# A change to a kernel

A Trainium2 kernel in raw Bass. Each change is traced through the code before it is run; then its result is given, and at the end why.

## The inputs

From the reference program:

~~~python
D_MODEL = 1024
BATCH = 1
SEQ = 1024
DEPTH = 1
N_META = 16
DA_HEADS = 8
DA_HEAD_DIM = 64
DA_VDIM = 2 * DA_HEAD_DIM
DA_WIDTH = DA_HEADS * DA_VDIM
RET_HEADS = 4
RET_QK_DIM = D_MODEL // RET_HEADS
RET_V_DIM = 2 * D_MODEL // RET_HEADS
RET_WIDTH = RET_HEADS * RET_V_DIM
RET_CHUNK = 128
Q_BLOCK = 128
D_FF = 4 * D_MODEL
NORM_EPS = 1e-6
SPLITS = (
    DA_HEADS * 2 * DA_HEAD_DIM,
    DA_HEADS * 2 * DA_HEAD_DIM,
    DA_WIDTH,
    RET_HEADS * RET_QK_DIM,
    RET_HEADS * RET_QK_DIM,
    RET_WIDTH,
    RET_WIDTH,
    D_MODEL,
    D_MODEL,
)
D_IN = sum(SPLITS)
SPLIT_POINTS = tuple(int(c) for c in np.cumsum(SPLITS)[:-1])
kernel_name = "hybrid_diffattn_retention_gated_block"
_drawn_inputs = setup_inputs
def setup_inputs(seed: int = 0) -> dict:
    key = jax.random.key(seed)
    ks = jax.random.split(key, 20)
    f = jnp.float32
    nrm = lambda k, shape, s: jax.random.normal(k, shape, f) * s
    return {
        "x": nrm(ks[0], (BATCH, SEQ, D_MODEL), 1.0),
        "meta_tokens": nrm(ks[1], (N_META, D_MODEL), 1.0),
        "norm_mix_g": 1.0 + nrm(ks[2], (DEPTH, D_MODEL), 0.02),
        "w_in": nrm(ks[3], (DEPTH, D_MODEL, D_IN), D_MODEL ** -0.5),
        "da_lambda_q1": nrm(ks[4], (DEPTH, DA_HEAD_DIM), 0.1),
        "da_lambda_k1": nrm(ks[5], (DEPTH, DA_HEAD_DIM), 0.1),
        "da_lambda_q2": nrm(ks[6], (DEPTH, DA_HEAD_DIM), 0.1),
        "da_lambda_k2": nrm(ks[7], (DEPTH, DA_HEAD_DIM), 0.1),
        "da_head_g": 1.0 + nrm(ks[8], (DEPTH, DA_VDIM), 0.02),
        "w_proj_da": nrm(ks[9], (DEPTH, DA_WIDTH, D_MODEL), DA_WIDTH ** -0.5),
        "w_proj_ret": nrm(ks[10], (DEPTH, RET_WIDTH, D_MODEL), RET_WIDTH ** -0.5),
        "w_out": nrm(ks[11], (DEPTH, D_MODEL, D_MODEL), D_MODEL ** -0.5),
        "norm_mlp_g": 1.0 + nrm(ks[12], (DEPTH, D_MODEL), 0.02),
        "w_up": nrm(ks[13], (DEPTH, D_MODEL, D_FF), D_MODEL ** -0.5),
        "w_down": nrm(ks[14], (DEPTH, D_FF, D_MODEL), D_FF ** -0.5),
        "final_norm_g": 1.0 + nrm(ks[15], (D_MODEL,), 0.02),
    }
def setup_inputs(seed=0):
    import zlib
    import numpy as np
    out = dict(_drawn_inputs(seed))
    spreads = {}
    factors = {'norm_mix_g': 2.803,
     'da_lambda_k1': 4.238,
     'da_lambda_q2': 4.444,
     'da_head_g': 6.464,
     'norm_mlp_g': 3.403,
     'final_norm_g': 2.849}
    for name, (base, spread) in spreads.items():
        noise = np.random.default_rng([zlib.crc32(name.encode()), seed]).standard_normal(out[name].shape)
        drawn = base * np.exp(spread * noise) if base else spread * noise
        out[name] = __import__('jax').numpy.asarray(drawn.astype(out[name].dtype))
    for name, factor in factors.items():
        out[name] = (out[name] * factor).astype(out[name].dtype)
    return out
~~~

## The kernel

This version passes the check below. Parts that the changes do not touch are left out, as marked.

~~~python
import math
from contextlib import ExitStack, contextmanager
import numpy as np
import concourse.bass as bass
from concourse import mybir
F32 = mybir.dt.float32
F32R = mybir.dt.float32r
I32 = mybir.dt.int32
ALU = mybir.AluOpType
ACT = mybir.ActivationFunctionType
AX_X = mybir.AxisListType.X
P = 128
D = 1024
KT = D // P
META = 16
SEQ = 1024
L = META + SEQ
TT = SEQ // P
PAD = P - META
LP = PAD + L
BANK = 512
HALF = SEQ // 2
EPS = 1e-6
MAP_ORIGIN = 16512
MAP_SIZE = 53200
DA_HEADS = 8
# ... lines 27 to 29 left out
MAP_ROWS = [slice(c * DH, (c + 1) * DH) for c in range(2)]
# ... lines 31 to 38 left out
KV_PARTS = [(0, META + 3 * P), (META + 3 * P, META + 6 * P), (META + 6 * P, L)]
KV_TILES = [(0, 4), (4, 7), (7, 9)]
Q_PARTS = [(META, META + HALF), (META + HALF, L)]
T_DA = 3 * DA_HEADS
# ... lines 43 to 68 left out
        before = {}
# ... lines 70 to 73 left out
                t.turn, t.per = turn, per[name]
            frozen = {k: t.n for k, t in self.of.items() if k not in per}
            yield turn
            for k, t in self.of.items():
                if k in before:
                    assert t.n - before[k] in (0, per[k]), (k, t.n - before[k], per[k])
                else:
                    assert t.n == frozen.get(k, 0), (k, t.n - frozen.get(k, 0), "missing")
        for name in per:
            t = self[name]
            t.turn = None
            t.n = before[name] + per[name] * turns
FIRST_SUMS = 1 + TT // 2
DA_TURN = {
# ... lines 88 to 94 stand in the diff
    "tr_full": 20, "tr_hi": 12, "tr_free0": 10, "tr_free1": 10, "sk_full": 9, "k_hi": 8,
    "k_ready": 8, "st_full": 8, "st_free": 8, "s_hi": 8, "s_ready": 8, "p_mul": 8, "p_hi": 8,
    "p_ready": 8, "o_full": 8, "o_sq": 8, "o_free": 8, "o_diag": 8, "ry_out0": 4, "ry_out1": 4,
    "g_out0": 4, "g_out1": 4, "dve": 96, "dec": 1,
}
MLP_TURN = {
    "w_split": 8, "w_used": 8, "proj_full": 24, "proj_free0": 12, "proj_free1": 12,
    "f_sq": 8, "f_hi": 8, "f_lo": 8,
}
SIGNALS = {
    "const_in": "ident, vecs or lamv is in", "table_in": "dist or decay is in",
    "meta_in": "meta tokens are in", **{f"x_in{j}": "token tile j is in" for j in range(TT)}, "raw_in0": "a weight tile is in", "raw_in1": "",
    "y_out0": "attention output is stored", "y_out1": "", "ry_out0": "retention output is stored",
    "ry_out1": "", "g_out0": "retention gate is stored", "g_out1": "",
# ... lines 109 to 124 left out
    "y_ready": "four query tiles are normalised",
    "dec": "this head's decay is in `dec`", "sk_full": "PE wrote scores and keys by token",
# ... lines 127 to 134 left out
    "gr_in": "raw gate tiles are back", "g_raw": "their sigmoid is there", "silu": "a gate's silu is there",
    "y_mul": "a retention tile is gated", "y_hi": "ScalarE rounded a branch's tile",
    "y_split": "its rest is there too", "mrg_hi": "ScalarE rounded half a tile of `acc`",
    "mrg_lo": "its rest is there too",
    "xt_in0": "transposed tokens are in", "xt_in1": "", "ht": "VectorE added them to the output's tile",
    "u2_hi": "ScalarE scaled and rounded the sum", "u2_lo": "its rest is there too",
    "f_sq": "VectorE squared the hidden features", "f_hi": "ScalarE rounded them",
    "f_lo": "their rest is there too", "fin": "a result tile is normalised",
}
def key_pieces(i):
    n = META + P * (i + 1)
    size = -(-n // -(-n // BANK) // META) * META
    return [(k, min(k + size, n)) for k in range(0, n, size)]
SC_PERIOD = 2 * 2 * sum(len(key_pieces(i)) for i in range(TT))
# ... lines 149 to 157 stand in the diff
    ctx = ExitStack()
    with ctx:
        ctx.enter_context(nc.sbuf_tensor("map", [P, MAP_SIZE], F32))
        def at(name, offset, shape, dtype=F32):
            size = int(np.prod(shape))
            assert offset + size <= MAP_SIZE, (name, offset + size)
            return nc.alloc_sbuf_tensor_at(name, [P, *shape], dtype, offset=MAP_ORIGIN + 4 * offset)
        class Area:
            def __init__(self, start):
                self.at = start
            def take(self, name, shape, dtype=F32):
                here = self.at
                self.at += (int(np.prod(shape)) + 7) // 8 * 8
                return at(name, here, shape, dtype)
        keep = Area(0)
        ident = keep.take("ident", [P])
# ... lines 174 to 186 left out
        ss = small[:, 0:9]
        rs = small[:, 9:18]
        ms = small[:, 18:27]
# ... lines 190 to 202 left out
        x_in = a.take("x_in", [TT, D])
        x_meta = a.take("x_meta", [D])
        junk0 = a.take("junk0", [D])
        diag0 = a.take("diag0", [TT, P])
        diag_m = a.take("diag_m", [P])
        junk_v = a.take("junk_v", [D])
        a = Area(work)
        qs = a.take("qs", [2, 2, SEQ], F32R)
        ks = a.take("ks", [2, 2, L], F32R)
        k_lo = a.take("k_lo", [2, L], F32R)
        v_da = a.take("v_da", [2, 9, 2, P], F32R)
        at_hi = a.take("at_hi", [9, P], F32R)
        at_lo = a.take("at_lo", [9, P], F32R)
        z = a.take("z", [2, 2, LP])
# ... lines 217 to 223 stand in the diff
        rq_hi = a.take("rq_hi", [DKT, SEQ], F32R)
        rq_lo = a.take("rq_lo", [DKT, SEQ], F32R)
        rk_hi = a.take("rk_hi", [DKT, LP], F32R)
        rk_lo = a.take("rk_lo", [DKT, LP], F32R)
        rv_hi = a.take("rv_hi", [9, RDV], F32R)
        rv_lo = a.take("rv_lo", [9, RDV], F32R)
        kt_hi = a.take("kt_hi", [RDK], F32R)
        kt_lo = a.take("kt_lo", [RDK], F32R)
        s_hi = a.take("s_hi", [DKT, RDV], F32R)
        s_lo = a.take("s_lo", [DKT, RDV], F32R)
        p_hi = a.take("p_hi", [P], F32R)
        p_lo = a.take("p_lo", [P], F32R)
        state = a.take("state", [DKT, RDV])
        p_f = a.take("p_f", [P])
# ... lines 238 to 269 left out
        psum = ctx.enter_context(nc.psum_tensor("psum", [P, 8, BANK], F32))
        PROJ, TR, SC, PV = 0, 2, 4, 7
        SK, ST, OUT = 4, 5, 7
        S = {name: ctx.enter_context(nc.semaphore(name)) for name in SIGNALS}
        block = ctx.enter_context(nc.Block())
        @block.sync
        def _(sp):
# ... lines 277 to 284 left out
        def _(pool):
# ... lines 286 to 316 left out
        def _(pe):
            seen = Tallies()
            turn = [0, 0, 0]
            def product(out, st_hi, st_lo, mv_hi, mv_lo, first, last):
                nc.tensor.matmul(out, st_hi, mv_hi, start=first, stop=False)
                nc.tensor.matmul(out, st_hi, mv_lo, start=False, stop=False)
                return nc.tensor.matmul(out, st_lo, mv_hi, start=False, stop=last)
# ... lines 324 to 341 left out
            def project(slot, mv_h, mv_l, part, first_use, between=None, at=KT // 2):
                c0, c1 = part
                b = take_proj()
                for k in range(KT):
# ... lines 346 to 348 left out
                    mm = nc.tensor.matmul(psum[:, b, 0:c1 - c0], w_hi[:, slot, cols], mv_h[:, k, c0:c1],
                                          start=k == 0, stop=False)
                    if first_use and k == 0:
                        mm.then_inc(S[first_use], 1)
                    nc.tensor.matmul(psum[:, b, 0:c1 - c0], w_hi[:, slot, cols], mv_l[:, k, c0:c1],
                                     start=False, stop=False)
                    mm = nc.tensor.matmul(psum[:, b, 0:c1 - c0], w_lo[:, slot, cols], mv_h[:, k, c0:c1],
                                          start=False, stop=k == KT - 1)
                mm.then_inc(S["proj_full"], 1)
# ... lines 358 to 367 left out
            for part in range(2):
                pe.wait_ge(S["diag"], part + 1)
                for m in range(KT):
                    b = norm_bank()
                    for j in range(4):
                        mm = nc.tensor.matmul(psum[:, b, j * P:(j + 1) * P],
                                              x_in[:, 4 * part + j, m * P:(m + 1) * P],
                                              diag0[:, 4 * part + j, :], start=True, stop=True)
                    mm.then_inc(S["n_full"], 1)
                if part == 0:
                    pe.wait_ge(S["diag_m"], 1)
                    b = norm_bank()
                    for m in range(KT):
                        mm = nc.tensor.matmul(psum[:, b, m * META:(m + 1) * META],
                                              x_meta[0:META, m * P:(m + 1) * P],
                                              diag_m[0:META, 0:META], start=True, stop=True)
                    mm.then_inc(S["n_full"], 1)
# ... lines 385 to 393 left out
            def da_values(part):
                last = (turn[0] - 2) % 2
                pe.wait_ge(S[f"proj_free{last}"], seen[f"proj_free{last}"].value())
                b = take_tr()
                for j, tok in enumerate(range(*KV_TILES[part])):
                    mm = nc.tensor.transpose(psum[:, b, j * P:(j + 1) * P],
                                             vt[:, tok * P:(tok + 1) * P], ident[:, :])
                mm.then_inc(S["tr_full"], 1)
# ... lines 402 to 408 left out
                    for k0, k1 in key_pieces(i):
                        bank, back = score_bank(turn[2])
                        turn[2] += 1
                        free = seen["sc_free"]
                        if free.n > back:
                            pe.wait_ge(S["sc_free"], free.value(back))
                        free.next()
                        out = psum[:, SC + bank, 0:k1 - k0]
                        nc.tensor.matmul(out, qs[:, p, c, q], ks[:, p, c, k0:k1], start=True, stop=False)
                        nc.tensor.matmul(out, qs[rows, p, c, q], k_lo[rows, p, k0:k1],
                                         start=False, stop=True).then_inc(S["sc_full"], 1)
            def da_turn_probs(s, g0, g1):
                b = take_tr()
                for j in range(g0, g1):
# ... lines 423 to 434 stand in the diff
                all_free("tr_free")
                free = seen["pv_free"]
                if free.n:
                    pe.wait_ge(S["pv_free"], free.value())
                free.next()
                for j in range(i + 2):
                    nc.tensor.matmul(psum[:, PV, 0:2 * P], at_hi[:, j, :], v_da[:, p, j, :, :],
                                     start=j == 0, stop=False)
                    mm = nc.tensor.matmul(psum[:, PV, 0:P], at_lo[:, j, :], v_da[:, p, j, 0, :],
                                          start=False, stop=j == i + 1)
                mm.then_inc(S["pv_full"], 1)
            def ret_gate(m, half, between):
                if half == 0:
                    next_weights()
                project(m % 2, u_hi, u_lo, Q_PARTS[half], None if half else "w_used", between)
            def da_step(s, more=True):
                i = s % TT
                da_scores(s)
                blocks = block_groups((s - 1) % TT) if s else []
                if s:
                    pe.wait_ge(S["a_ready"], seen["a_ready"].next())
                for g0, g1 in blocks[:2]:
                    da_turn_probs(s - 1, g0, g1)
# ... lines 458 to 465 stand in the diff
                    da_group(i, middle)
                else:
                    ret_gate(i // 2, i % 2, middle)
                if s:
                    da_values_sum(s - 1)
            for g in range(8):
                if g == 1:
                    pe.wait_ge(S["n_free"], groups)
                    pe.wait_ge(S["pads"], 2)
                da_group(g)
                if g in (1, 2, 3):
                    da_values(g - 1)
            for s in range(DA_PEEL):
                da_step(s)
            with seen.loop(pe, 3, DA_TURN):
                for s in range(DA_PEEL, DA_PEEL + 2 * TT):
                    da_step(s)
            for s in range(DA_PEEL + 6 * TT, 8 * TT):
                da_step(s, more=s < 7 * TT)
            pe.wait_ge(S["a_ready"], seen["a_ready"].next())
# ... lines 486 to 492 stand in the diff
                b = take_tr()
                for j, tok in enumerate(range(*KV_TILES[part])):
                    mm = nc.tensor.transpose(psum[:, b, j * P:(j + 1) * P],
                                             rvt[:, tok * P:(tok + 1) * P], ident[:, :])
                mm.then_inc(S["tr_full"], 1)
            def ret_turn_y(c):
                pe.wait_ge(S["o_diag"], seen["o_diag"].next())
                b = take_tr()
                for j in range(DVT):
                    mm = nc.tensor.matmul(psum[:, b, j * P:(j + 1) * P], o_n[:, c % 2, j * P:(j + 1) * P],
                                          diag_o[:, c % 2, :], start=True, stop=True)
                mm.then_inc(S["tr_full"], 1)
            def ret_scores(c):
# ... lines 506 to 508 left out
                if c >= 0:
                    q = slice(c * P, (c + 1) * P)
                    for d in range(DKT):
                        mm = product(psum[:, SK, 0:P], rk_hi[:, d, cols], rk_lo[:, d, cols],
                                     rq_hi[:, d, q], rq_lo[:, d, q], d == 0, d == DKT - 1)
                if c < TT - 1:
                    for d in range(DKT):
                        out = psum[:, SK, (d + 1) * P:(d + 2) * P]
                        nc.tensor.matmul(out, rk_hi[:, d, cols], ident_r[:, :], start=True, stop=False)
                        mm = nc.tensor.matmul(out, rk_lo[:, d, cols], ident_r[:, :], start=False, stop=True)
                mm.then_inc(S["sk_full"], 1)
            def ret_state(c):
# ... lines 521 to 524 left out
                for d in range(DKT):
                    cols = slice(d * P, (d + 1) * P)
                    mm = product(psum[:, ST + d, :], kt_hi[:, cols], kt_lo[:, cols],
                                 rv_hi[:, c + 1, :], rv_lo[:, c + 1, :], True, True)
                mm.then_inc(S["st_full"], 1)
# ... lines 530 to 600 left out
            for hr in range(RET_HEADS):
                operand_ready(DVT)
                hi, lo = r_hi[hr % 3], r_lo[hr % 3]
                for mp in range(4):
                    next_weights()
                    slot = mp % 2
                    for m2 in range(2):
                        for half in range(2):
                            b = take_proj()
                            tok = slice(half * HALF, (half + 1) * HALF)
                            for k in range(DVT):
                                cols = slice((m2 * DVT + k) * P, (m2 * DVT + k + 1) * P)
                                mm = nc.tensor.matmul(psum[:, b, :], w_hi[:, slot, cols], hi[:, k, tok],
                                                      start=k == 0, stop=False)
                                if (m2, half, k) == (0, 0, 0):
                                    mm.then_inc(S["w_used"], 1)
                                nc.tensor.matmul(psum[:, b, :], w_hi[:, slot, cols], lo[:, k, tok],
                                                 start=False, stop=False)
                                mm = nc.tensor.matmul(psum[:, b, :], w_lo[:, slot, cols], hi[:, k, tok],
                                                      start=False, stop=k == DVT - 1)
                            mm.then_inc(S["proj_full"], 1)
            def turn_o():
# ... lines 623 to 625 left out
                for j in range(4):
                    mm = nc.tensor.transpose(psum[:, out, j * P:(j + 1) * P],
                                             o_st[:, b, j * P:(j + 1) * P], ident[:, :])
                mm.then_inc(S["tr_full"], 1)
# ... lines 630 to 641 left out
            def mlp(first):
# ... lines 643 to 654 left out
                def down(b, tok, half, ks):
                    out = slice(half * BANK, (half + 1) * BANK)
                    st = slice(tok * P, (tok + 1) * P)
                    for k in ks:
                        mm = nc.tensor.matmul(psum[:, b, :], f_hi[:, k, st], wd_hi[:, k, out],
                                              start=k == 0, stop=False)
                        if (tok, half, k) == (0, 0, 0):
                            mm.then_inc(S["w_used"], 1)
                        nc.tensor.matmul(psum[:, b, :], f_hi[:, k, st], wd_lo[:, k, out],
                                         start=False, stop=False)
                        mm = nc.tensor.matmul(psum[:, b, :], f_lo[:, k, st], wd_hi[:, k, out],
                                              start=False, stop=k == FF_BLOCK - 1)
                    return mm
# ... lines 668 to 684 left out
        def _(act):
# ... lines 686 to 695 left out
            def bank_tr():
                b = turn[1] % 2
                turn[1] += 1
                seen["tr_full"].next()
                seen[f"tr_free{b}"].next()
                return TR + b
# ... lines 702 to 710 left out
            for name in ("y_out0", "y_out1", "ry_out0", "ry_out1"):
                act.sem_inc(S[name], 16)
                seen[name].n = 1
            for dst, src in ((lamv[:, :, :], t["lamv"]), (vecs[:, :], t["vecs"]), (ident[:, :], t["ident"])):
# ... lines 715 to 723 left out
            step(nc.scalar.activation(junk0[0:META, :], x_meta[0:META, :], ACT.Square,
                                      accum_out=ss[0:META, 0:1]))
            def square(j):
                act.wait_ge(S[f"x_in{j}"], 16)
                settle()
                step(nc.scalar.activation(junk0[:, :], x_in[:, j, :], ACT.Square,
                                          accum_out=ss[:, j + 1:j + 2]))
            groups = 0
            def norm_turned(part, m):
                nonlocal groups
                groups += 1
                c0 = META + part * BANK
                act.wait_ge(S["n_full"], groups)
                nc.scalar.activation(u_hi[:, m, c0:c0 + BANK], psum[:, TR + (groups - 1) % 4, :], ACT.Copy,
# ... lines 738 to 746 left out
            for m in range(KT):
                last = nc.scalar.activation(u_hi[:, m, 0:META],
                                            psum[:, TR + (groups - 1) % 4, m * META:(m + 1) * META],
                                            ACT.Copy, scale=vecs[:, m:m + 1])
            last.then_inc(S["n_hi"], 1)
            for m in range(KT):
                norm_turned(1, m)
            def da_group(g, p):
                b = bank_proj()
                filled("proj_full")
                if g < 3:
                    c0, c1 = KV_PARTS[g]
                    nc.scalar.activation(vt[:, PAD + c0:PAD + c1], psum[:, b, 0:c1 - c0], ACT.Copy)\
                        .then_inc(free(b), 1)
                else:
                    c0, c1 = KV_PARTS[g - 3] if g < 6 else ((g - 6) * HALF, (g - 5) * HALF)
                    dst = ks if g < 6 else qs
                    for c in range(2):
                        src = psum[MAP_ROWS[c], b, 0:c1 - c0]
                        last = nc.scalar.activation(dst[MAP_ROWS[c], p, c, c0:c1], src, ACT.Copy)
                        if g < 6:
                            last = nc.scalar.activation(dst[MAP_ROWS[1 - c], p, c, c0:c1], src, ACT.Copy)
                    last.then_inc(S["proj_hi"], 1)
            def da_values(part, p):
                b = bank_tr()
# ... lines 772 to 776 left out
            def da_turned(g0, g1):
                b = bank_tr()
# ... lines 779 to 783 left out
            def da_y(head, half):
                b = bank_tr()
                filled("tr_full")
                slot = stores[0] % 2
                stores[0] += 1
                out = seen[f"y_out{slot}"]
                act.wait_ge(S[f"y_out{slot}"], out.value16())
                sem_b = free(b)
                nc.scalar.activation(y_st[:, slot, :], psum[:, b, :], ACT.Copy, scale=g_head)\
                    .then_inc(sem_b, 1)
                act.wait_ge(sem_b, seen[f"tr_free{b - TR}"].value())
                out.next()
                act.dma_start(t["yd"][head, :, half * HALF:(half + 1) * HALF], y_st[:, slot, :])\
                    .then_inc(S[f"y_out{slot}"], 16)
# ... lines 798 to 801 left out
                    zc = z[:, s % 2, c, PAD:PAD + nk]
                    nc.scalar.activation(zc, zc, ACT.Exp, bias=nb[:, c:c + 1], scale=DA_SCALE,
                                         accum_out=sums[:, s % 2, c:c + 1]).then_inc(S["expd"], 1)
            def da_low(s):
                wait("pv_full")
                nc.scalar.activation(y_low[:, s % 2, :], psum[:, PV, P:2 * P], ACT.Copy,
                                     scale=rec[:, s % 2, 0:1]).then_inc(S["pv_low"], 1)
            def da_step(s, head, more=True):
                i = s % TT
                blocks = block_groups((s - 1) % TT) if s else []
                for g0, g1 in blocks[:2]:
                    da_turned(g0, g1)
                if s > 1:
                    da_low(s - 2)
# ... lines 816 to 823 stand in the diff
                    da_group(i, (s // TT + 1) % 2)
                else:
                    raw_gate(0, i // 2, i % 2)
            def raw_gate(head, m, half):
                b = bank_proj()
                filled("proj_full")
                out = seen[f"g_out{half}"]
                if out.n:
                    act.wait_ge(S[f"g_out{half}"], out.value16())
                out.next()
                nc.scalar.activation(g_st[:, half, :], psum[:, b, :], ACT.Copy).then_inc(free(b), 1)
                act.wait_ge(free(b), seen[f"proj_free{b}"].value())
                act.dma_start(t["gr"][head, :, m, half * HALF:(half + 1) * HALF], g_st[:, half, :])\
                    .then_inc(S[f"g_out{half}"], 16)
            for g in range(8):
                da_group(g, 0)
                if g in (1, 2, 3):
                    da_values(g - 1, 0)
            for s in range(DA_PEEL):
                da_step(s, 0)
            with seen.loop(act, 3, DA_TURN) as pair:
                for s in range(DA_PEEL, DA_PEEL + 2 * TT):
                    da_step(s, pair * 2 + s // TT)
            for s in range(DA_PEEL + 6 * TT, 8 * TT):
                da_step(s, s // TT, more=s < 7 * TT)
            for g0, g1 in block_groups(TT - 1):
# ... lines 850 to 856 stand in the diff
                t0, t1 = KV_TILES[part]
                nc.scalar.activation(rv_hi[:, t0:t1, m * P:(m + 1) * P],
                                     psum[:, b, 0:(t1 - t0) * P].rearrange("p (t n) -> p t n", n=P),
                                     ACT.Copy).then_inc(S["tr_hi"], 1)
            def ret_hi(dst):
                b = bank_proj()
                filled("proj_full")
                nc.scalar.activation(dst, psum[:, b, 0:dst.shape[-1]], ACT.Copy)\
                    .then_inc(S["proj_hi"], 1)
            def ret_keys(head):
                nc.scalar.activation(kt_hi[:, :], psum[:, SK, P:P + RDK], ACT.Copy,
                                     scale=dec[:, P + 1:P + 2]).then_inc(S["k_hi"], 1)
            def ret_state():
                wait("st_free")
                nc.scalar.activation(s_hi[:, :, :], state[:, :, :], ACT.Copy).then_inc(S["s_hi"], 1)
            def ret_y(head, c):
                b = bank_tr()
# ... lines 874 to 883 left out
                act.dma_start(t["yr"][head, :, :, c * P:(c + 1) * P], ry_st[:, slot, :, :])\
                    .then_inc(S[f"ry_out{slot}"], 16)
            with seen.loop(act, RET_HEADS, RET_TURN) as head:
                late = []
                for m in range(DVT):
                    for part in range(3):
                        b = bank_proj()
                        filled("proj_full")
                        c0, c1 = KV_PARTS[part]
                        nc.scalar.activation(rvt[:, PAD + c0:PAD + c1], psum[:, b, 0:c1 - c0], ACT.Copy)\
# ... lines 894 to 897 left out
                for d in range(DKT):
                    for part in range(3):
                        c0, c1 = KV_PARTS[part]
                        ret_hi(rk_hi[:, d, PAD + c0:PAD + c1])
# ... lines 902 to 909 left out
                ret_keys(head)
                ret_state()
                for c in range(TT):
# ... lines 913 to 915 left out
                    if c < TT - 1:
                        ret_keys(head)
                    wait("o_free")
                    nc.scalar.activation(junk3[:, :], o_n[:, c % 2, :], ACT.Square,
                                         accum_out=ss[:, c % 2:c % 2 + 1]).then_inc(S["o_sq"], 1)
                    if c < TT - 1:
                        ret_state()
                    raw_gate(head + 1, c // 2, c % 2)
                    if c:
                        ret_y(head, c - 1)
                ret_y(head, TT - 1)
# ... lines 927 to 995 left out
            for hr in range(RET_HEADS - 1):
# ... lines 997 to 1003 left out
                for _ in range(16):
# ... lines 1005 to 1021 left out
            for g in range(2 * KT):
                m, tok = g // 2, slice((g % 2) * HALF, (g % 2 + 1) * HALF)
                b = bank_proj()
                bank_tr()
# ... lines 1026 to 1032 left out
            def mlp(first=False):
                for g in range(2 * FF_BLOCK):
# ... lines 1035 to 1043 left out
                    if first:
                        if g:
                            settle()
                        step(nc.scalar.activation(junk6[:, :], h2[:, g, :], ACT.Square,
                                                  accum_out=ss[:, g:g + 1]))
                for _ in range(2 * TT):
# ... lines 1050 to 1060 left out
            for j in range(TT):
# ... lines 1062 to 1065 left out
                step(nc.scalar.activation(f_r[:, :, :], h2[:, j, :].rearrange("p (a n) -> p a n", a=2),
                                          ACT.Square, accum_out=ss[:, j:j + 1]))
# ... lines 1068 to 1073 left out
        def _(dve):
# ... lines 1075 to 1080 left out
                turn[0] += 1
                seen["proj_full"].next()
                seen[f"proj_free{b}"].next()
                return PROJ + b
            def bank_tr():
                b = turn[1] % 2
                turn[1] += 1
                seen["tr_full"].next()
                seen[f"tr_free{b}"].next()
                return TR + b
            def filled(name):
                dve.wait_ge(S[name], seen[name].value())
            def free(b):
                return S[f"proj_free{b}" if b < TR else f"tr_free{b - TR}"]
# ... lines 1095 to 1103 stand in the diff
                                             ALU.mult, ALU.add))
            def rsqrt_steps(c0, c1, steps):
                x, y, w = ms[:, c0:c1], rs[:, c0:c1], nt[:, c0:c1]
                for _ in range(steps):
                    link(nc.vector.tensor_tensor(w, y, y, ALU.mult))
# ... lines 1109 to 1115 stand in the diff
                if len(dst.shape) == 3:
                    src = src.rearrange("p (t n) -> p t n", n=P)
                return nc.vector.tensor_tensor(dst, src, hi.bitcast(F32), ALU.subtract)
            nc.vector.memset(small[:, :], 0.0).then_inc(S["pads"], 1)
            dve.wait_ge(S["pads"], 1)
            dve.wait_ge(S["const_in"], 16 * 3)
            for j in range(2):
                last = nc.vector.tensor_tensor_reduce(lamv[:, 2 * j, :], lamv[:, 2 * j, :], lamv[:, 2 * j + 1, :],
                                                      1.0, 0.0, ALU.mult, ALU.add, lam[:, j:j + 1])
            last.then_inc(S["lam"], 1)
            nc.vector.tensor_copy(ident_r[:, :], ident[:, :])
            def square(j):
                dve.wait_ge(S[f"x_in{j}"], 16)
                link(nc.vector.tensor_tensor_reduce(junk_v[:, :], x_in[:, j, :], x_in[:, j, :], 1.0, 0.0,
                                                    ALU.mult, ALU.add, ss[:, j + 1:j + 2]))
            def diagonals(part):
                dve.wait_ge(S["act"], 3 + 2 * part)
                c0, c1 = (0, 5) if part == 0 else (5, 9)
                rsqrt(c0, c1, D)
                for j in range(4 * part, 4 * part + 4):
                    last = nc.vector.tensor_scalar(diag0[:, j, :], ident[:, :], rs[:, j + 1:j + 2], None,
                                                   ALU.mult)
                last.then_inc(S["diag"], 1)
            groups = 0
            def norm_turned(part, m):
                nonlocal groups
                groups += 1
                c0 = META + part * BANK
                wait("n_hi")
                nc.vector.scalar_tensor_tensor(u_lo[:, m, c0:c0 + BANK], psum[:, TR + (groups - 1) % 4, :],
                                               vecs[:, m:m + 1], u_hi[:, m, c0:c0 + BANK].bitcast(F32),
                                               ALU.mult, ALU.subtract).then_inc(S["n_free"], 1)
# ... lines 1148 to 1150 left out
            nc.vector.tensor_scalar(diag_m[:, :], ident[:, :], rs[:, 0:1], None, ALU.mult)\
# ... lines 1152 to 1160 left out
            for m in range(KT):
                last = nc.vector.scalar_tensor_tensor(u_lo[:, m, 0:META],
                                                      psum[:, TR + (groups - 1) % 4, m * META:(m + 1) * META],
                                                      vecs[:, m:m + 1], u_hi[:, m, 0:META].bitcast(F32),
                                                      ALU.mult, ALU.subtract)
            last.then_inc(S["n_free"], 1)
# ... lines 1167 to 1169 left out
            link(nc.vector.tensor_tensor(lam[:, 4:5], lam[:, 3:4], lam[:, 2:3], ALU.subtract))
            nc.vector.tensor_scalar(neglam, lam[:, 4:5], -LAM_INIT, None, ALU.add)
            link(nc.vector.tensor_scalar(g_head, vecs[:, 2 * KT:2 * KT + 1], 1.0 - LAM_INIT, None, ALU.mult))
            dve.wait_ge(S["table_in"], 32)
            for par in range(2):
                nc.vector.memset(z[:, par, 0, 0:PAD], 0.0)
            nc.vector.memset(vt[:, 0:PAD], 0.0).then_inc(S["pads"], 1)
            def da_group(g, p):
# ... lines 1178 to 1181 left out
                c0, c1 = KV_PARTS[g - 3] if g < 6 else ((g - 6) * HALF, (g - 5) * HALF)
                for c in range(2):
                    rows, other = MAP_ROWS[c], MAP_ROWS[1 - c]
                    if g < 6:
                        hi, lo = ks[rows, p, c, c0:c1], k_lo[rows, p, c0:c1]
                    else:
                        hi, lo = qs[rows, p, c, c0:c1], qs[other, p, c, c0:c1]
                    last = nc.vector.tensor_tensor(lo, psum[rows, b, 0:c1 - c0], hi.bitcast(F32), ALU.subtract)
                last.then_inc(free(b), 1)
            def da_values(part, p):
                b = bank_tr()
# ... lines 1193 to 1196 left out
            def da_logits(s):
                i = s % TT
                pieces = key_pieces(i)
                for c in range(2):
                    for j, (k0, k1) in enumerate(pieces):
# ... lines 1202 to 1206 left out
                        nc.vector.tensor_tensor_reduce(z[:, s % 2, c, PAD + k0:PAD + k1], psum[:, b, 0:k1 - k0],
                                                       bias[:, off:off + k1 - k0], 1.0, -3e38,
                                                       ALU.add, ALU.max, mx[:, c, j:j + 1])\
# ... lines 1210 to 1212 left out
                link(nc.vector.tensor_reduce(mxc[:, :], mx[:, :, 0:len(pieces)], AX_X, ALU.max))
                nc.vector.tensor_scalar(nb[:, :], mxc[:, :], -DA_SCALE, None, ALU.mult).then_inc(S["nb"], 1)
                seen["nb"].next()
            def da_turned(g0, g1):
                b = bank_tr()
                wait("tr_hi")
                low(at_lo[:, g0:g1, :], b, at_hi[:, g0:g1, :], (g1 - g0) * P).then_inc(free(b), 1)
            def da_combine(s):
                par = s % 2
                wait("expd", 2)
                link(nc.vector.reciprocal(rec[:, par, :], sums[:, par, :]))
                link(nc.vector.tensor_scalar(cf, sums[:, par, 0:1], neglam, rec[:, par, 1:2],
                                             ALU.mult, ALU.mult))
                nk = META + P * (s % TT + 1)
# ... lines 1227 to 1233 stand in the diff
                nc.vector.scalar_tensor_tensor(y, psum[:, PV, 0:P], rec[:, s % 2, 0:1],
                                               y_low[:, s % 2, :], ALU.mult, ALU.add)\
                    .then_inc(S["pv_free"], 1)
# ... lines 1237 to 1251 stand in the diff
                else:
                    bank_proj()
            def next_slope():
                link(nc.vector.tensor_scalar(bias[:, :], bias[:, :], 0.5, None, ALU.mult))
            def da_step(s, more=True):
                i = s % TT
                blocks = block_groups((s - 1) % TT) if s else []
                da_logits(s)
                for g0, g1 in blocks[:2]:
                    da_turned(g0, g1)
                if s > 1:
# ... lines 1263 to 1279 stand in the diff
            for g in range(8):
                da_group(g, 0)
                if g in (1, 2, 3):
                    da_values(g - 1, 0)
            for s in range(DA_PEEL):
                da_step(s)
            with seen.loop(dve, 3, DA_TURN):
                for s in range(DA_PEEL, DA_PEEL + 2 * TT):
                    da_step(s)
            for s in range(DA_PEEL + 6 * TT, 8 * TT):
                da_step(s, more=s < 7 * TT)
            for g0, g1 in block_groups(TT - 1):
# ... lines 1292 to 1301 stand in the diff
                for d in range(DKT):
                    nc.vector.memset(x[:, d, 0:PAD].bitcast(F32), 0.0)
            nc.vector.memset(rvt[:, 0:PAD], 0.0).then_inc(S["pads"], 1)
            def ret_values(m, part):
                b = bank_tr()
                wait("tr_hi")
                t0, t1 = KV_TILES[part]
                cols = slice(m * P, (m + 1) * P)
                low(rv_lo[:, t0:t1, cols], b, rv_hi[:, t0:t1, cols], (t1 - t0) * P).then_inc(free(b), 1)
            def ret_low(hi, lo):
                b = bank_proj()
                wait("proj_hi")
                low(lo, b, hi, lo.shape[-1]).then_inc(free(b), 1)
            def ret_keys(head):
                wait("k_hi")
                nc.vector.scalar_tensor_tensor(kt_lo[:, :], psum[:, SK, P:P + RDK], dec[:, P + 1:P + 2],
                                               kt_hi[:, :].bitcast(F32), ALU.mult, ALU.subtract)\
                    .then_inc(S["k_ready"], 1)
            def state_add(first):
# ... lines 1321 to 1325 left out
                else:
                    ins = nc.vector.scalar_tensor_tensor(flat, flat, dec[:, P + 2:P + 3], src,
                                                         ALU.mult, ALU.add)
# ... lines 1329 to 1334 left out
            with seen.loop(dve, RET_HEADS, RET_TURN) as head:
                nc.vector.tensor_copy(dec[:, :], decay[:, head, :]).then_inc(S["dec"], 1)
# ... lines 1337 to 1345 left out
                for d in range(DKT):
                    for part in range(3):
                        c0, c1 = KV_PARTS[part]
                        ret_low(rk_hi[:, d, PAD + c0:PAD + c1], rk_lo[:, d, PAD + c0:PAD + c1])
# ... lines 1350 to 1357 left out
                ret_keys(head)
                state_add(True)
                state_low()
                for c in range(TT):
                    wait("sk_full")
                    nc.vector.tensor_tensor(p_f[:, :], psum[:, SK, 0:P], dec[:, 0:P], ALU.mult)\
# ... lines 1364 to 1367 left out
                    if c < TT - 1:
                        ret_keys(head)
                    wait("o_full")
                    nc.vector.tensor_scalar(o_n[:, c % 2, :], psum[:, OUT, :], dec[:, P:P + 1], None,
                                            ALU.mult).then_inc(S["o_free"], 1)
# ... lines 1373 to 1376 left out
                    nc.vector.tensor_scalar(diag_o[:, c % 2, :], ident[:, :], rs[:, c % 2:c % 2 + 1], None,
                                            ALU.mult).then_inc(S["o_diag"], 1)
# ... lines 1379 to 1381 left out
                    bank_tr()
# ... lines 1383 to 1395 left out
            for m in range(KT):
                for half in range(2):
# ... lines 1398 to 1401 left out
                    nc.vector.tensor_tensor(acc[:, m, half * HALF:(half + 1) * HALF], psum[:, b, :],
                                            gate[:, (m % 2) * 2 + half, :], ALU.mult).then_inc(free(b), 1)
                if m + 2 < KT:
                    count_gate(m + 2)
            for _ in range(KT):
                bank_proj()
            def gate_y(n):
                wait("silu")
                nc.vector.tensor_tensor(y_in[:, n % 2, :], y_in[:, n % 2, :], g_in[:, n % 2, :], ALU.mult)\
# ... lines 1411 to 1422 left out
            def ret_add(g):
# ... lines 1424 to 1427 left out
                link(nc.vector.tensor_tensor(psum[:, b, :], psum[:, b, :], g_ret[:, m, tok], ALU.mult))
                nc.vector.tensor_tensor(acc[:, m, tok], acc[:, m, tok], psum[:, b, :], ALU.add)\
# ... lines 1430 to 1448 left out
            def add_turned(g):
                m, half = g // 2, g % 2
                b = bank_tr()
                filled("tr_full")
                h = h2[:, 4 * half:4 * half + 4, m * P:(m + 1) * P]
                nc.vector.tensor_tensor(h, h, psum[:, b, :].rearrange("p (t n) -> p t n", n=P), ALU.add)\
                    .then_inc(free(b), 1)
            for g in range(2 * KT):
# ... lines 1457 to 1460 left out
                nc.vector.tensor_tensor(h_t[:, b, :], o_st[:, b, :], xt_in[:, m % 2, tok], ALU.add)\
# ... lines 1462 to 1464 left out
                nc.vector.scalar_tensor_tensor(y_lo[:, m, tok], h_t[:, b, :], vecs[:, KT + m:KT + m + 1],
                                               y_hi[:, m, tok].bitcast(F32), ALU.mult, ALU.subtract)\
# ... lines 1467 to 1472 left out
            def mlp(first=False, then=None):
                for g in range(2 * FF_BLOCK):
                    b = bank_proj()
                    dve.wait_ge(free(b), seen[f"proj_free{b}"].value())
                    nc.vector.tensor_tensor(f_s[:, b, :], f_r[:, b, :], f_r[:, b, :], ALU.mult)\
# ... lines 1478 to 1485 left out
                if first:
                    dve.wait_ge(S["act"], FIRST_SUMS + TT)
                    link(nc.vector.tensor_scalar(ms[:, 0:TT], ss[:, 0:TT], 1.0 / D, EPS, ALU.mult, ALU.add))
                    link(nc.vector.reciprocal(rs2, ms[:, 0:TT]))
                for tok in range(TT):
                    for half in range(2):
# ... lines 1492 to 1495 left out
                        nc.vector.scalar_tensor_tensor(h, psum[:, b, :], rs2[:, tok:tok + 1], h, ALU.mult,
                                                       ALU.add).then_inc(free(b), 1)
                    if then and tok:
                        then(tok - 1)
            def finish(j):
# ... lines 1501 to 1506 left out
                nc.vector.scalar_tensor_tensor(out_st[:, j % 2, :], h2[:, j, :], rs[:, j:j + 1],
                                               g_fin[:, :], ALU.mult, ALU.mult).then_inc(S["fin"], 1)
# ... lines 1509 to 1516 left out
def weight_stream(w_in, w_da, w_ret, w_out, w_up, w_down):
# ... lines 1518 to 1520 left out
    for h in range(DA_HEADS):
# ... lines 1522 to 1529 left out
    both = np.concatenate([gate_a[:2], np.stack([da[:-2], gate_a[2:]], axis=1).reshape(-1, P, D), da[-2:]])
# ... lines 1531 to 1549 left out
def kernel(x, meta_tokens, norm_mix_g, w_in, da_lambda_q1, da_lambda_k1, da_lambda_q2, da_lambda_k2,
# ... lines 1551 to 1553 left out
    np_in = {
# ... lines 1555 to 1565 left out
        "ident": np.eye(P, dtype=np.float32),
# ... lines 1567 to 1576 left out
    t["yd"] = nc.dram_tensor("y_da_scratch", (DA_HEADS, P, SEQ), F32, kind="Internal").ap()
# ... lines 1578 to 1582 left out
~~~

## The check

Each version is built for the chip and then run in the instruction-level simulator with its race detector on. The run must end, and the outputs must be finite and agree with the reference within bounds. A version can fail by a data race, a semaphore race, a deadlock, NaN or inf, wrong values, a read of memory that it has not written, or a refusal by the build. The simulator fills memory that was never written with NaN and refuses most reads of bytes that still belong to an earlier tile.

## Change 1, to the kernel above

~~~diff
--- before.py
+++ after.py
@@ -88,7 +88,7 @@
     "w_split": 6, "w_used": 6, "proj_full": 16, "proj_hi": 10, "proj_free0": 8, "proj_free1": 8,
     "tr_full": 38, "tr_hi": 34, "tr_free0": 19, "tr_free1": 19, "sc_full": 56, "sc_free": 56,
     "nb": 16, "expd": 32, "a_ready": 16, "pv_full": 16, "pv_low": 16, "pv_free": 16,
-    "y_ready": 4, "y_out0": 2, "y_out1": 2, "dve": 114,
+    "y_ready": 4, "y_out0": 2, "y_out1": 2, "dve": 90,
 }
 RET_TURN = {
     "w_split": 12, "w_used": 12, "proj_full": 30, "proj_hi": 10, "proj_free0": 15, "proj_free1": 15,
@@ -149,9 +149,8 @@
 def score_bank(n):
     n %= SC_PERIOD
     return n % 3, (1 if n < 2 else 2)
-DA_PEEL = 4
-def y_group(s):
-    return (s - 3) // 4 - 1
+DA_PEEL = TT
+NORM_AT, TURN_AT = (1, 4, 5, 6), (6, 7)
 def block_groups(i):
     return [(k, min(k + 4, i + 2)) for k in range(0, i + 2, 4)]
 def build(nc, t):
@@ -217,7 +216,7 @@
         bias = a.take("bias", [L])
         vt = a.take("vt", [LP])
         y_low = a.take("y_low", [2, P])
-        y_q = a.take("y_q", [2, 4, P])
+        y_q = a.take("y_q", [2, TT, P])
         y_st = a.take("y_st", [2, BANK])
         junk1 = a.take("junk1", [P])
         a = Area(work)
@@ -423,12 +422,12 @@
                     mm = nc.tensor.transpose(psum[:, b, (j - g0) * P:(j - g0 + 1) * P],
                                              z[:, s % 2, 0, j * P:(j + 1) * P], ident[:, :])
                 mm.then_inc(S["tr_full"], 1)
-            def da_turn_y(par):
+            def da_turn_y(head, half):
                 pe.wait_ge(S["y_ready"], seen["y_ready"].next())
                 b = take_tr()
                 for j in range(4):
-                    mm = nc.tensor.transpose(psum[:, b, j * P:(j + 1) * P], y_q[:, par, j, :],
-                                             ident[:, :])
+                    mm = nc.tensor.transpose(psum[:, b, j * P:(j + 1) * P],
+                                             y_q[:, head % 2, 4 * half + j, :], ident[:, :])
                 mm.then_inc(S["tr_full"], 1)
             def da_values_sum(s):
                 p, i = (s // TT) % 2, s % TT
@@ -458,8 +457,8 @@
                 def middle():
                     for g0, g1 in blocks[2:]:
                         da_turn_probs(s - 1, g0, g1)
-                    if i in (3, 7) and s > 4:
-                        da_turn_y(y_group(s) % 2)
+                    if i in TURN_AT and s > TT:
+                        da_turn_y(s // TT - 1, TURN_AT.index(i))
                     if more and i in (1, 2, 3):
                         da_values(i - 1)
                 if more:
@@ -486,7 +485,8 @@
             for n, (g0, g1) in enumerate(block_groups(TT - 1)):
                 da_turn_probs(8 * TT - 1, g0, g1)
             da_values_sum(8 * TT - 1)
-            da_turn_y(y_group(8 * TT + 3) % 2)
+            for half in range(2):
+                da_turn_y(DA_HEADS - 1, half)
             def ret_values(m, part):
                 last = (turn[0] - 2) % 2
                 pe.wait_ge(S[f"proj_free{last}"], seen[f"proj_free{last}"].value())
@@ -816,8 +816,8 @@
                 da_exp(s)
                 for g0, g1 in blocks[2:]:
                     da_turned(g0, g1)
-                if i in (3, 7) and s > 4:
-                    da_y(head - (1 if i == 3 else 0), 1 if i == 3 else 0)
+                if i in TURN_AT and s > TT:
+                    da_y(head - 1, TURN_AT.index(i))
                 if more and i in (1, 2, 3):
                     da_values(i - 1, (s // TT + 1) % 2)
                 if more:
@@ -850,7 +850,8 @@
                 da_turned(g0, g1)
             da_low(8 * TT - 2)
             da_low(8 * TT - 1)
-            da_y(7, 1)
+            for half in range(2):
+                da_y(DA_HEADS - 1, half)
             def ret_values(m, part):
                 b = bank_tr()
                 filled("tr_full")
@@ -1095,9 +1096,10 @@
             def link(ins):
                 ins.then_inc(S["dve"], 1)
                 dve.wait_ge(S["dve"], seen["dve"].next())
-            def rsqrt_guess(c0, c1, n):
+            def mean(c0, c1, n):
+                link(nc.vector.tensor_scalar(ms[:, c0:c1], ss[:, c0:c1], 1.0 / n, EPS, ALU.mult, ALU.add))
+            def rsqrt_guess(c0, c1):
                 x, y, w = ms[:, c0:c1], rs[:, c0:c1], nt[:, c0:c1]
-                link(nc.vector.tensor_scalar(x, ss[:, c0:c1], 1.0 / n, EPS, ALU.mult, ALU.add))
                 link(nc.vector.tensor_scalar(w.bitcast(I32), x.bitcast(I32), 1, None,
                                              ALU.logical_shift_right))
                 link(nc.vector.tensor_scalar(y.bitcast(I32), w.bitcast(I32), -1.0, float(0x5F3759DF),
@@ -1109,7 +1111,8 @@
                     link(nc.vector.scalar_tensor_tensor(w, w, -0.5, x, ALU.mult, ALU.mult))
                     link(nc.vector.scalar_tensor_tensor(y, w, 1.5, y, ALU.add, ALU.mult))
             def rsqrt(c0, c1, n):
-                rsqrt_guess(c0, c1, n)
+                mean(c0, c1, n)
+                rsqrt_guess(c0, c1)
                 rsqrt_steps(c0, c1, 3)
             def low(dst, b, hi, n):
                 src = psum[:, b, 0:n]
@@ -1227,7 +1230,7 @@
                 z0, z1 = z[:, par, 0, PAD:PAD + nk], z[:, par, 1, PAD:PAD + nk]
                 nc.vector.scalar_tensor_tensor(z0, z1, cf, z0, ALU.mult, ALU.add).then_inc(S["a_ready"], 1)
             def da_y(s):
-                j, par = s % 4, (s // 4) % 2
+                j, par = s % TT, (s // TT) % 2
                 wait("pv_low")
                 seen["pv_free"].next()
                 y = y_q[:, par, j, :]
@@ -1237,15 +1240,19 @@
                 dve.wait_ge(S["pv_free"], seen["pv_free"].value())
                 link(nc.vector.tensor_tensor_reduce(junk1[:, :], y, y, 1.0, 0.0, ALU.mult, ALU.add,
                                                     ss[:, j:j + 1]))
-            def da_norm_start():
-                rsqrt_guess(0, 4, P)
-                rsqrt_steps(0, 4, 1)
-            def da_norm_end(s):
-                rsqrt_steps(0, 4, 2)
-                for j in range(4):
-                    y = y_q[:, (s // 4) % 2, j, :]
-                    last = nc.vector.tensor_scalar(y, y, rs[:, j:j + 1], None, ALU.mult)
-                last.then_inc(S["y_ready"], 1)
+            def da_norm(head, part):
+                if part == 0:
+                    mean(0, TT, P)
+                if part == 1:
+                    rsqrt_guess(0, TT)
+                    rsqrt_steps(0, TT, 1)
+                if part == 2:
+                    rsqrt_steps(0, TT, 2)
+                if part >= 2:
+                    for j in range(4 * (part - 2), 4 * (part - 1)):
+                        y = y_q[:, head % 2, j, :]
+                        last = nc.vector.tensor_scalar(y, y, rs[:, j:j + 1], None, ALU.mult)
+                    last.then_inc(S["y_ready"], 1)
             def group_of(s):
                 if s < 7 * TT:
                     da_group(s % TT, (s // TT + 1) % 2)
@@ -1263,17 +1270,15 @@
                     da_y(s - 2)
                 for g0, g1 in blocks[2:]:
                     da_turned(g0, g1)
-                if i in (3, 7) and s > 4:
+                if i in TURN_AT and s > TT:
                     bank_tr()
                 if more and i in (1, 2, 3):
                     da_values(i - 1, (s // TT + 1) % 2)
-                if i % 4 == 1 and s > 4:
-                    da_norm_start()
-                if i % 4 == 2 and s > 4:
-                    da_norm_end(s - 3)
                 if s:
                     group_of(s - 1)
                 da_combine(s)
+                if i in NORM_AT and s > TT:
+                    da_norm(s // TT - 1, NORM_AT.index(i))
                 if i == TT - 1 and more:
                     next_slope()
             next_slope()
@@ -1292,10 +1297,11 @@
                 da_turned(g0, g1)
             da_y(8 * TT - 2)
             da_y(8 * TT - 1)
-            da_norm_start()
-            da_norm_end(8 * TT - 1)
+            for part in range(4):
+                da_norm(DA_HEADS - 1, part)
             group_of(8 * TT - 1)
-            bank_tr()
+            for _ in range(2):
+                bank_tr()
             for slot in range(2):
                 dve.wait_ge(S[f"y_out{slot}"], 16 * (1 + DA_HEADS))
             for x in (rk_hi, rk_lo):
~~~

### Trace

1. Hunks in order.
 - `DA_TURN["dve"]`: 114 becomes 90.
 - `DA_PEEL`: 4 becomes 8; `y_group` goes; `NORM_AT` and `TURN_AT` appear.
 - `y_q`: `[2,4,P]` becomes `[2,8,P]`, which moves `y_st` and `junk1`.
 - PE `da_turn_y(head, half)`: reads `y_q`, waits `y_ready`, fills a TR bank. It is called at i = 6, 7 and twice at the end.
 - ACT `da_y`: called at i = 6, 7 and twice at the end.
 - DVE: `mean` is split from `rsqrt_guess`; `rsqrt` calls both.
 - DVE `da_y`: j = s % 8, parity by head, `ss[:, j]`.
 - DVE `da_norm` in four parts replaces start/end, at i = 1, 4, 5, 6, after `da_combine`.
 - DVE `bank_tr()` moves to i = 6, 7, with two at the end.

2. The `dve` count. Per step there is one link in `da_logits` (the reduce), two in `da_combine` and one in `da_y`: 4 × 16 = 64 per turn. Two `next_slope` make 66. One norm has mean 1, guess 2, and three refinement steps of 3 links, so 12. Before: four norms, 48, sum 114. Now: two norms, 24, sum 90. The constant agrees.

3. Loop coverage. The peel runs s = 0..7, the loop traces s = 8..23 three times (real 8..55), and the tail starts at `DA_PEEL + 6 * TT` = 56 and runs to 63. `more=s < 7 * TT` is false throughout the tail. ACT's head is `pair * 2 + s // TT`, so 1..6, and `da_y(head - 1)` stores heads 0..5; the tail stores 6 and the final pair stores 7. `group_of(55)` at s = 56 still takes `da_group(7, 1)`, matching PE's and ACT's group at step 55. Every head is stored once.

4. Does the score-bank seam survive the new peel? One head makes 28 score pieces, so the loop begins at n = 28 and traces to 83, with the seam at 56. There n = 56 takes bank 0, last used at 54, leaving one newer use: back 1. n = 57 takes bank 1, last used at 55: back 1. n = 58 takes bank 2, last used at 53. The tail begins at 84, and 84 % 56 = 28, as for the real 196. The pattern repeats properly. Projections number 16 per turn, TR uses 38 and weight tiles 6, all even, so two-slot parities repeat too.

5. Is `ss` complete when `mean` runs, and can it be overwritten early? For head 0, `da_y(7)` runs at s = 9, i = 1, and `da_norm(0, 0)` is at the end of that step. The reductions pass through `link`, so `ss[:, 0:8]` has landed. The next write to `ss[:, 0]` is `da_y(8)` at s = 10; `mean` was linked first. `ms`, `rs` and `nt` have no other printed writer between i = 1 and i = 6. Part 1 (i = 4) reads `ms`; part 2 (i = 5) applies two more refinements; part 3 (i = 6) only scales. Three refinements are still made, on eight columns inside nine-column areas.

6. Same-engine read after write. The Trainium skill's VectorE page says the DRAIN does not make such a read safe. Scaling reads `rs`, whose last write is linked. It reads `y_q`, whose writer increments `pv_free`, followed by `dve.wait_ge(S["pv_free"], ...)`; the linked reduction follows. Each scaling is in place on a separate j. This closes.

7. `y_ready` against PE. Part 2 scales j = 0..3 and its last instruction increments; part 3 does j = 4..7. PE at i = 6 waits for the first and reads `4 * half + j` = 0..3; at i = 7 it waits for the second and reads 4..7. While PE reads the first half, DVE may write the second; the bytes are disjoint. Counts: loop 4 per turn, total 12, tail 2, end 2, sum 16, equal on both sides. Only DVE increments it.

8. `y_q` reuse. Head 2 writes parity 0 first in `da_y(16)`, at s = 18. PE read head 0 at steps 14 and 15. `da_y(16)` waits `pv_low`, which ACT gives after `pv_full` for s = 16, issued by PE after those transposes. The TensorE page states that matmuls complete in program order, so the write is ordered. Norm of head 0 at s = 13, 14 touches parity 0 while `da_y(11)`, `da_y(12)` write parity 1.

9. Could the move deadlock? At step 6 PE stops in `middle` for part 2. DVE gives it at the end of step 5, after `group_of(4)` (PE group 4 done earlier) and `da_combine(5)`, which waits ACT's exp of step 5. PE already needs `a_ready` of 5 in step 6, so only DVE's own work remains. At step 7 PE needs part 3, after `da_combine(6)`. ACT gives `expd` for 6 before its `da_y`, and that `da_y` waits only for the transposes PE makes in step 6. DVE's `group_of(5)` needs ACT's group 5, earlier still. No cycle appears.

10. TR order. At i = 6 the preceding step has i = 5, with 7 blocks in two groups; at i = 7 there are 8 blocks, two groups. `blocks[2:]` is empty, so each engine counts two probability turns, then one y turn; `da_values` is absent there. At the end all three engines count three probability groups, then two y turns. Totals stay 38 per turn, `tr_hi` 34, four y stores, two per slot. ACT's self-wait on `tr_free` meets only its own last increment, because the same bank is refilled by PE only after its free wait in `take_tr`; that body is partly left out.

11. End of phase. DVE does `da_y(62)`, `da_y(63)`, then parts 0..3 for head 7; PE performs `da_values_sum(63)` before waiting, and ACT gives `da_low(63)` before `da_y`. No wait is circular. Each `y_out` slot reaches 16 × (1 + 8), as DVE waits.

12. Space. Growth is 1024 words, 4 KiB per partition. The attention area sums to 4096 + 4160 + 2080 + 4608 + 2304 + 4608 + 1040 + 1152 + 256 + 2048 + 1024 + 128 = 27504 words, 110016 bytes. The limit is 53200 words, leaving 25696 for what lies before `work`. That declaration is left out; the visible names there (`u_hi`, `u_lo` 16640, weight buffers about 6144, tables and small tiles), with `g_st` 1024 at the end of the map, suggest about 25200 but cannot be totalled. This is a residual doubt, as is any left-out reuse of the moved `y_st` by a retention buffer; the printed DVE `y_out` waits precede its retention memsets.

13. Other callers of `rsqrt_guess`. The printed ones, `rsqrt` and `da_norm`, use the new form. The retention turn's `dve` 96 is 8 × 12, consistent with whole `rsqrt` calls; the exact lines are left out. Slices, engines and dtypes of the added instructions remain legal.

14. No failure follows from the printed lines. The riskiest new access is DVE overwriting a parity of `y_q` after PE's later turns, closed by `wait("pv_low")`. The chief remaining risk is the tight space total. The forecast is a pass.

Verdict before the run: it passes the check (chance of passing: 85 in 100).

### Result

The version passed the check.

## Why change 1 passed

A near version failed with a data race:

~~~text
PsumBankConflict: PSUM bank conflict (core 0): DVE READ(psum) and the earlier PE WRITE(psum) both use PSUM bank 3, partitions 0-31, and nothing orders them: the earlier instruction is PE instruction #3517 and engine DVE is only synchronized with PE instructions through #3492.
Prior Instruction I-2939 :  PE Matmult wait:S[tr_free1]>=R[PE_tmp_2905] out=[dt.float32@psum_set+1536:[[4096, 128], [1, 128]]] in=[dt.float32@ident_49_set:[[128, 128], [1, 128]], dt.float32@rvt_95_set+512:[[1152, 128], [1, 128]]] start_tensor_calc=True stop_tensor_calc=True is_transpose=True tile_size=(128, 128) tile_position=(0, 0) 
[cut]
~~~

From that version to this one:

~~~diff
--- before.py
+++ after.py
@@ -1301,5 +1301,6 @@
                 da_norm(DA_HEADS - 1, part)
             group_of(8 * TT - 1)
-            bank_tr()
+            for _ in range(2):
+                bank_tr()
             for slot in range(2):
                 dve.wait_ge(S[f"y_out{slot}"], 16 * (1 + DA_HEADS))
~~~

At the end of the attention phase the change makes PE and ACT each take two y turns of the TR banks: `for half in range(2):` around `da_turn_y` and `da_y`. DVE touches neither turn, so it only counts them. `for _ in range(2):` / `bank_tr()` keeps its count level. The total is 14 probability groups × 8 heads, 24 value turns and 16 y turns: 152, even, so retention starts in bank 2.

The near version calls `bank_tr()` once. DVE then stands at 151 and takes bank 3 for its first `ret_values`, where PE and ACT used bank 2. Its `wait("tr_hi")` is counted separately, so it covers ACT's rounding of the first turn and says nothing about bank 3.

The message fits: DVE reads bank 3 while PE's transpose writes `psum_set+1536` (3 × 512) from `rvt_95_set+512`. That is token tile 4, the start of the second part in `KV_TILES`. That the DVE reader is the first `ret_values` is likely, since the message does not print it.

The deciding rule comes from the code: each engine derives its TR bank from its own turn count, so the counts must match. The message and the Trainium skill's PSUM page name the hazard: two engines on one bank and quadrant must be ordered.

On a chip. No chip run of this version is shown, and a pass in the simulator leaves that open.

The trace in hindsight. The forecast was right. Step 10 decided it: "At the end all three engines count three probability groups, then two y turns" is the property whose loss broke the near version. Step 14 ranked `y_q` reuse as riskiest, and passed over this count. The numbers recount: 90 links, 28 score pieces per head, 38 TR turns per pair, 16 `y_ready`, 27504 words. One clause of step 9 is false: ACT's `da_y` does not wait "only for the transposes PE makes in step 6", since it also waits on `y_out` for an earlier store from the same slot. That store was already issued, so the conclusion stands. Steps 10, 12 and 13 leaned on left-out lines (`take_tr`, the buffers before `work`, the retention `rsqrt`); "about 25200" in step 12 was a guess. The pass settles that the space fits and that the moved `y_st` does no harm in the simulator.

To carry over. When a change adds or regroups turns of a rotating PSUM bank, count the turns on every engine that tracks the rotation, including an engine that only skips them, and check the parity where the next phase begins.
